# A change to a kernel

A Trainium2 kernel in Tile. Each change is traced through the code before it is run; then its result is given, and at the end why.

## The inputs

From the reference program:

~~~python
D_MODEL = 1024
BATCH = 1
SEQ = 256
DEPTH = 2
N_MIXERS = 2
N_CONV_LAYERS = (DEPTH + 1) // 2
N_MLA_LAYERS = DEPTH // 2
N_DENSE_LAYERS = (DEPTH + 1) // 2
N_MOE_LAYERS = DEPTH // 2
CONV_WIDTH = 3
N_HEADS = 8
QK_NOPE_DIM = 128
QK_ROPE_DIM = 64
QK_HEAD_DIM = QK_NOPE_DIM + QK_ROPE_DIM
V_HEAD_DIM = 128
Q_LORA_RANK = 384
KV_LORA_RANK = 256
ROPE_THETA = 10000.0
Q_BLOCK = 128
D_FF_DENSE = 2816
N_EXPERTS = 8
TOP_K = 2
D_FF_EXPERT = 2048
EPS = 1e-6
DEPTH_2 = 1
CHUNK = 64
MEM_LEN = 256
FOX_HEADS = 8
FOX_HEAD_DIM = 64
FOX_WIDTH = FOX_HEADS * FOX_HEAD_DIM
POOL_WIDTH = D_MODEL - FOX_WIDTH
POOL_WINDOWS = (2, 4, 8, 16)
POOL_GROUPS = len(POOL_WINDOWS)
POOL_GROUP_DIM = POOL_WIDTH // POOL_GROUPS
IN_COLS = 3 * FOX_WIDTH + POOL_WIDTH + FOX_HEADS
MEM_HEADS = 4
MEM_HEAD_DIM = 128
MEM_WIDTH = MEM_HEADS * MEM_HEAD_DIM
D_FF = ((-(-8 * D_MODEL // 3) + 255) // 256) * 256
_drawn_inputs = setup_inputs
def setup_inputs(seed=0):
    out = dict(first_inputs(seed))
    for name, value in second_inputs(seed + 1).items():
        if name != "x":
            out[name + "_2"] = value
    return out
def setup_inputs(seed=0):
    import zlib
    import numpy as np
    out = dict(_drawn_inputs(seed))
    spreads = {}
    factors = {'mla_q_a_norm': 8.0,
     'mla_kv_a_norm': 6.504,
     'mla_q_norm': 8.0,
     'mla_k_norm': 7.701,
     'g_q_fox_2': 6.218,
     'g_k_fox_2': 8.0,
     'g_mem_q_2': 8.0,
     'g_mem_kv_2': 8.0,
     'g_q_mem_2': 8.0,
     'g_k_mem_2': 8.0,
     'g_ffn_2': 8.0}
    for name, (base, spread) in spreads.items():
        noise = np.random.default_rng([zlib.crc32(name.encode()), seed]).standard_normal(out[name].shape)
        drawn = base * np.exp(spread * noise) if base else spread * noise
        out[name] = __import__('jax').numpy.asarray(drawn.astype(out[name].dtype))
    for name, factor in factors.items():
        out[name] = (out[name] * factor).astype(out[name].dtype)
    return out
~~~

## The kernel

This version passes the check below. Parts that the changes do not touch are left out, as marked.

~~~python
import math
from contextlib import ExitStack
import numpy as np
import concourse.bass as bass
import concourse.tile as tile
from concourse import mybir
from concourse.masks import make_identity
from concourse._compat import with_exitstack
F32 = mybir.dt.float32
F32R = mybir.dt.float32r
BF16 = mybir.dt.bfloat16
I32 = mybir.dt.int32
# ... lines 13 to 17 left out
P = 128
D = 1024
S = 256
NT = S // P
KD = D // P
# ... lines 23 to 28 left out
ROPE = 64
QK = NOPE + ROPE
QL = 384
KVL = 256
NE = 8
FE = 2048
CAP = 128
FH = 8
FD = 64
FW = 512
MH = 4
MD = 128
# ... lines 41 to 44 left out
C3 = float(np.float32(TWO_PI - C1 - C2))
RAW, WSP = 4, 3
PIECES = 2
# ... lines 48 to 55 stand in the diff
        self.src, self.cols = src, cols
        self.raw = self.hi = self.lo = None
        self.first = self.last = None
    def __getitem__(self, s):
        return self.hi[:, s], self.lo[:, s]
class Parts:
    def __init__(self, pieces):
        self.pieces = pieces
    def __call__(self, k, s=slice(0, S)):
# ... lines 65 to 67 left out
class Body:
    def __init__(self, ctx, tc, t, out):
# ... lines 70 to 72 left out
        self.raw = ent(tc.tile_pool(name="raw", bufs=RAW))
        self.wsp = ent(tc.tile_pool(name="wsp", bufs=WSP))
        self.act = ent(tc.tile_pool(name="act", bufs=1))
# ... lines 76 to 90 stand in the diff
        self.loaded = done = need = 0
        def piece():
            i, j = done // PIECES, done % PIECES
            while self.loaded <= i:
                self.load(order)
            c = order[i]
            if j == 0:
                c.hi = self.wsp.tile([P, c.cols], F32R, tag="wh", name=f"wh{i}")
                c.lo = self.wsp.tile([P, c.cols], F32R, tag="wl", name=f"wl{i}")
            w = c.cols // PIECES
# ... lines 101 to 121 stand in the diff
        return self.ps.tile([P, 512 if dt == F32 else 1024], dt, tag=tag, name=f"ps{self.n}", bufs=BANKS[tag])
    def buf(self, tag, shape, dt=F32):
        self.n += 1
        return self.act.tile(shape, dt, tag=tag, name=f"{tag}_{self.n}", bufs=TAGS.get(tag, 1 if tag.startswith("row") else 2))
    def split(self, src):
        n = src.shape[-1]
        if n == S:
            both = self.buf("w2", [P, 2, S], F32R)
            hi, lo = both[:, 0], both[:, 1]
        else:
            hi, lo = self.buf("w2", [P, n], F32R), self.buf("w2", [P, n], F32R)
        self.split_to(hi, lo, src)
        return hi, lo
    def split_to(self, hi, lo, src):
        self.nc.scalar.copy(hi, src)
        self.nc.vector.tensor_tensor(lo, src, hi.bitcast(F32), ALU.subtract)
    def mm3(self, ps, a, b, start, stop):
        mm = self.nc.tensor.matmul
        mm(ps, lhsT=a[0], rhs=b[0], start=start, stop=False)
        mm(ps, lhsT=a[1], rhs=b[0], start=False, stop=False)
        mm(ps, lhsT=a[0], rhs=b[1], start=False, stop=stop)
    def row(self, name, n, tag=None):
        r = self.buf(tag or "row" + name, [P, n])
        v = self.t["rows"]
        self.nc.sync.dma_start(r, bass.AP(tensor=v.tensor, offset=v.offset + self.t["off"][name], ap=[[0, P], [1, n]]))
        return r
    def rstd(self, tag, ss, n, width):
        nc = self.nc
        v, r = self.buf(tag + "v", [P, n]), self.buf(tag + "r", [P, n])
# ... lines 151 to 161 stand in the diff
        nc.gpsimd.memset(self.mhalf, -0.5)
    def constants(self):
        nc, c = self.nc, self.const
        self.cols = c.tile([P, 40], F32, name="cols")
        nc.scalar.dma_start(self.cols, self.t["cols"])
# ... lines 167 to 170 left out
        nc.gpsimd.affine_select(self.mask, self.mask, pattern=[[-1, P]], base=0, channel_multiplier=1,
                                compare_op=ALU.is_ge, fill=NEG)
        self.triu = c.tile([P, P], F32, name="triu")
        nc.gpsimd.memset(self.triu, 1.0)
        nc.gpsimd.affine_select(self.triu, self.triu, pattern=[[1, P]], base=0, channel_multiplier=-1,
                                compare_op=ALU.is_ge, fill=0.0)
# ... lines 177 to 187 left out
        raw = c.tile([P, 2, KD, 8], F32, name="nraw")
# ... lines 189 to 193 left out
    def rope_tables(self):
# ... lines 195 to 200 left out
        R = 32
# ... lines 202 to 206 left out
        n = self.buf("ang", [P, NT, R])
        ni = self.buf("ang", [P, NT, R], I32)
# ... lines 209 to 214 left out
        w = self.buf("ang", [P, NT, R])
        a2 = self.buf("ang", [P, NT, R])
        def wrap(dst, src):
            nc.vector.tensor_scalar(w, src, math.pi, -TWO_PI, op0=ALU.is_gt, op1=ALU.mult)
            nc.vector.tensor_add(dst, src, w)
# ... lines 220 to 224 left out
        wrap(ang, ang)
        nc.scalar.activation(self.sin[:, :, R:], ang, AF.Sin)
        nc.scalar.activation(self.cos[:, :, :R], a2, AF.Sin)
# ... lines 228 to 234 stand in the diff
        if nxt:
            nxt.stats(t, n)
# ... lines 237 to 270 stand in the diff
            for n in range(2):
                if start:
                    acc[t, n] = self.bank()
                w = slice(r * D + n * 512, r * D + (n + 1) * 512)
                self.mm3(acc[t, n], (part[0][:, ts], part[1][:, ts]), c[w], start, False)
    def conv(self, norm, nxt):
        nc, t_ = self.nc, self.t
        cin = [self.chunk(t_["conv_in"][i]) for i in range(12)]
        cout = [self.chunk(t_["conv_out"][i]) for i in range(4)]
        feat, got, acc = {}, {}, {}
        def begin():
            for t in range(NT):
# ... lines 283 to 290 stand in the diff
            for h in range(2):
                o = feat[2 * i + h] = b[:, h * S:(h + 1) * S]
                for k in range(KD):
                    w = slice((h * KD + k) * P, (h * KD + k + 1) * P)
                    self.mm3(o, c[w], norm.xT(k), k == 0, k == KD - 1)
            for j in range(KD):
                if 3 * j + 2 in (2 * i, 2 * i + 1):
                    gated(j)
        def gated(j):
            oc, ou, ob = (feat.pop(3 * j + i) for i in range(3))
            cw = self.cols[:, 0:24].rearrange("p (j w) -> p j w", w=3)
            cs, v, y, z = (self.buf("e1", [P, n]) for n in (S, S + 2, S, S))
# ... lines 303 to 307 left out
                nc.vector.scalar_tensor_tensor(y, v[:, q:q + S], cw[:, j, q:q + 1], y, op0=ALU.mult, op1=ALU.add)
            nc.vector.tensor_mul(z, y, ob)
            got[j] = self.split(z)
# ... lines 311 to 317 stand in the diff
                self.add(self.rope_tables if i else self.constants)
            if i in (5, 8):
                d = i // 3 - 1
                self.add(lambda d=d: out(d), cout[d])
        self.close(acc, [(cout[j // 2], j % 2, lambda j=j: got[j]) for j in range(4, 8)], nxt, False)
    def ffn(self, norm, gu0, gu, down, nxt):
        nc = self.nc
        c0 = [self.chunk(gu0[i]) for i in range(4)]
        cu = [self.chunk(gu[i]) for i in range(NF - 4)]
        cd = [self.chunk(down[i]) for i in range(NF // 2)]
        acc, got, rows = {}, {}, {}
        def row_part(i, t):
            if i % 2 == 0:
                rows[i // 2, t] = self.bank()
            for kk in range(4):
                k = 4 * (i % 2) + kk
                self.mm3(rows[i // 2, t], norm.xT(k, slice(t * P, (t + 1) * P)), c0[i][kk * 512:(kk + 1) * 512],
                         k == 0, k == KD - 1)
        def rows_act():
            hs = []
            for t in range(NT):
                sg, h = self.buf("w2", [P, 512]), self.buf("w2", [P, 512])
# ... lines 340 to 342 left out
            rows["h"] = hs
        def rows_turn():
            th, tl = self.buf("n4", [P, 4, S], F32R), self.buf("n4", [P, 4, S], F32R)
            for t in range(NT):
                b = self.bank("t")
                for k in range(4):
                    nc.tensor.transpose(b[:, k * P:(k + 1) * P], rows["h"][t][:, k * P:(k + 1) * P], self.ident)
                ts = slice(t * P, (t + 1) * P)
                self.split_to(th[:, :, ts], tl[:, :, ts], b.rearrange("p (k m) -> p k m", m=P))
            for k in range(4):
                got[k] = th[:, k], tl[:, k]
        def up(j):
            b = self.bank()
            for i in range(2):
                for k in range(KD):
                    w = slice((i * KD + k) * P, (i * KD + k + 1) * P)
                    self.mm3(b[:, i * S:(i + 1) * S], cu[j - 4][w], norm.xT(k), k == 0, k == KD - 1)
            sg, h = self.buf("e1", [P, S]), self.buf("e1", [P, S])
            nc.scalar.activation(sg, b[:, :S], AF.Silu)
            nc.vector.tensor_mul(h, sg, b[:, S:])
            got[j] = self.split(h)
# ... lines 364 to 376 stand in the diff
        self.add(lambda: up(5), cu[1])
        self.add(lambda: out(0), cd[0])
        self.add(lambda: up(6), cu[2])
# ... lines 380 to 386 left out
        self.close(acc, [(cd[j // 2], j % 2, lambda j=j: got[j]) for j in range(2 * d, NF)], nxt, False)
    def rows(self, acc, xT, c, k0, kn, cols, t, start, stop):
        if start:
            acc[t] = self.bank()
        for kk in range(kn):
            k = k0 + kk
            self.mm3(acc[t][:, :cols], xT(k, slice(t * P, (t + 1) * P)), c[kk * cols:(kk + 1) * cols],
                     start and kk == 0, stop and kk == kn - 1)
# ... lines 395 to 406 left out
    def causal_exp(self, bs, scale):
        nc = self.nc
        m, s, r = (self.buf(n, [P, NT, 2]) for n in ("sm", "ss", "sr"))
        ps = [self.buf("w2", [P, 384]) for _ in bs]
# ... lines 411 to 418 left out
        for h, b in enumerate(bs):
            for t, sl in cut:
                nc.scalar.activation(ps[h][:, sl], b[:, sl], AF.Exp, bias=m[:, t, h:h + 1],
                                     scale=1.0 if scale is None else scale[:, t, h:h + 1], accum_out=s[:, t, h:h + 1])
# ... lines 423 to 442 left out
    def mla(self, norm, nxt, other):
# ... lines 444 to 447 left out
        ck = [self.chunk(t_["w_ukv"][i], 2 * 512) for i in range(4)]
        co = [self.chunk(t_["w_o"][i]) for i in range(4)]
        g, st = {}, {}
        accq, acckv, acc = {}, {}, {}
        def begin():
            for name, n, key in (("q_norm", QK, "q"), ("k_norm", QK, "k"), ("q_a", QL, "qa"), ("kv_a", KVL, "kva")):
                g[key] = self.row(name, n)
        def prepare():
            g["ch"], g["cl"] = self.buf("c6", [P, 5, S], F32R), self.buf("c6", [P, 5, S], F32R)
            g["kr"], g["ssr"] = self.buf("kr", [P, NT, ROPE]), self.buf("ssr", [P, NT])
        def latent(t, b, n, k0, gain):
            ss, dn, hn = self.buf("lss", [P, 1]), self.buf("q", [P, QL]), self.buf("q", [P, QL])
# ... lines 460 to 464 left out
        def kv_latent(t):
            b = acckv[t]
            g["tkv", t] = latent(t, b, KVL, 3, g["kva"])
            nc.scalar.activation(self.buf("w2", [P, QL])[:, :ROPE], b[:, KVL:320], AF.Square,
                                 accum_out=g["ssr"][:, t:t + 1])
            kg = self.buf("kg", [P, 1, ROPE])
            nc.vector.tensor_mul(kg[:, 0], b[:, KVL:320], g["k"][:, NOPE:])
            self.rope(g["kr"][:, t:t + 1, None, :], kg[:, :, None, :], slice(t, t + 1), 1)
# ... lines 473 to 520 left out
        def turn(c):
            d = st[c]
            br = self.bank("t")
            for i, rope in enumerate(d["rope"]):
                for t in range(NT):
                    nc.tensor.transpose(br[:, i * S + t * P:i * S + (t + 1) * P], rope[:, t].rearrange("p h d -> p (h d)"),
                                        self.ident)
            dr = self.buf("w2", [P, 2, S])
            nc.scalar.copy(dr.rearrange("p h s -> p (h s)"), br)
            out = []
            for src, cp in ((d.pop("q"), nc.vector.tensor_copy), (d.pop("k"), nc.scalar.copy)):
                b = self.bank("t")
                for t in range(NT):
                    for h in range(2):
                        nc.tensor.transpose(b[:, h * S + t * P:h * S + (t + 1) * P], src[:, t, h, :NOPE], self.ident)
                dd = self.buf("w2", [P, 2, S])
                cp(dd.rearrange("p h s -> p (h s)"), b)
                out.append(dd)
            d["qT"], d["kT"] = out
            d["rT"] = dr
        def scores(c):
            d = st[c]
            rs = [slice(h * ROPE, (h + 1) * ROPE) for h in range(2)]
# ... lines 544 to 549 left out
        def values(c):
# ... lines 551 to 556 left out
            hs = slice(2 * c, 2 * c + 2)
            self.split_to(g["oh"][:, hs], g["ol"][:, hs], o.rearrange("p (h s) -> p h s", s=S))
        def out(c):
            for r in range(2):
                self.project(acc, co[c], r, (g["oh"][:, 2 * c + r], g["ol"][:, 2 * c + r]), c == 0 and r == 0)
        self.add(begin)
        A = lambda i, t: self.add(lambda: self.rows(acckv, norm.xT, ca[i], 4 * i, 4, 320, t, i == 0, i == 1), ca[i])
# ... lines 564 to 574 stand in the diff
        self.add(lambda: g["tkv", 1]())
        B(1, 1)
        self.add(lambda: q_latent(1))
        step = dict(
            K=lambda c: self.add(lambda: keys(c), ck[c]), Q=lambda c: self.add(lambda: queries(c), cq[c]),
            R=lambda c: self.add(lambda: rotate(c)), U=lambda c: self.add(lambda: unit(c)),
# ... lines 581 to 587 stand in the diff
    def transposed(self, src, nk, xh, xl, t):
        b = self.bank("t")
        for k in range(nk):
            self.nc.tensor.transpose(b[:, k * P:(k + 1) * P], src[:, k * P:(k + 1) * P], self.ident)
        ts = slice(t * P, (t + 1) * P)
        self.split_to(xh[:, :nk, ts], xl[:, :nk, ts], b[:, :nk * P].rearrange("p (k m) -> p k m", m=P))
    def rope(self, dst, src, ts, nh):
        nc = self.nc
        R = ROPE // 2
        nt = ts.stop - ts.start
        cos, sin = self.cos[:, ts, None, :], self.sin[:, ts, None, :]
        tmp = self.buf("e1", [P, nt, nh, ROPE])
        nc.vector.tensor_mul(dst, src, cos.to_broadcast([P, nt, nh, ROPE]))
        nc.vector.tensor_mul(tmp[:, :, :, :R], src[:, :, :, R:], sin[:, :, :, :R].to_broadcast([P, nt, nh, R]))
        nc.vector.tensor_mul(tmp[:, :, :, R:], src[:, :, :, :R], sin[:, :, :, R:].to_broadcast([P, nt, nh, R]))
        nc.vector.tensor_add(dst, dst, tmp)
    def moe(self, norm, nxt, other):
        nc, t_ = self.nc, self.t
        g = {}
        def narrow(t):
            ts = slice(t * P, (t + 1) * P)
            b = self.bank()
            for k in range(KD):
                xh, xl = norm.xT(k, ts)
                nc.tensor.matmul(b[:, :16], lhsT=xh, rhs=self.router[:, k], start=k == 0, stop=False)
                nc.tensor.matmul(b[:, :8], lhsT=xl, rhs=self.router[:, k, :8], start=False, stop=k == KD - 1)
            return b
        def route(t):
            if t == 0:
                g["mask"], g["gate"] = self.buf("rm", [P, NT, NE], BF16), self.buf("rg", [P, NT, NE])
            mask, gate = g["mask"], g["gate"]
            b = g["l", t]
            l2, l, p, m, s = (self.buf("r" + n, [P, NE]) for n in ("l2", "l", "p", "mx", "s"))
            nc.scalar.copy(l2, b[:, 8:16])
            nc.vector.tensor_add(l, l2, b[:, :8])
            nc.vector.tensor_reduce(m[:, 0:1], l, axis=AX.X, op=ALU.max, negate=True)
            nc.scalar.activation(p, l, AF.Exp, bias=m[:, 0:1], accum_out=s[:, 0:1])
            nc.vector.reciprocal(s[:, 1:2], s[:, 0:1])
            nc.vector.tensor_scalar(p, p, s[:, 1:2], None, op0=ALU.mult)
            top, idx, idf, k1 = self.buf("rt", [P, 8]), self.buf("ri", [P, 8], U32), self.buf("rf", [P, 8]), self.buf("rk", [P, 8])
            nc.vector.max(top, p)
            nc.vector.max_index(idx, top, p)
            nc.vector.tensor_copy(idf, idx)
            nc.vector.tensor_scalar(k1, self.iota[:, :NE], idf[:, 0:1], None, op0=ALU.is_equal)
            nc.vector.scalar_tensor_tensor(mask[:, t], self.iota[:, :NE], idf[:, 1:2], k1, op0=ALU.is_equal, op1=ALU.add)
            nc.vector.tensor_add(s[:, 2:3], top[:, 0:1], top[:, 1:2])
            nc.vector.reciprocal(s[:, 3:4], s[:, 2:3])
            nc.vector.scalar_tensor_tensor(gate[:, t], p, s[:, 3:4], mask[:, t], op0=ALU.mult, op1=ALU.mult)
        def rank():
# ... lines 637 to 652 left out
        def overflow():
            most = nc.values_load(g["cnt"][0:1, 0:1], min_val=0, max_val=S)
            with self.tc.If(most > CAP):
# ... lines 656 to 678 stand in the diff
        cin = [self.chunk(t_["w_in"][i]) for i in range(6)]
        cpin = [self.chunk(t_["w_pin"][i]) for i in range(2)]
        cpool = self.chunk(t_["w_pool"], 512)
        co = [self.chunk(t_["w_out"][i]) for i in range(4)]
        g, acc = {}, {}
        acs = [{}, {}, {}]
        def begin():
# ... lines 686 to 689 left out
        def forget(t):
            ts = slice(t * P, (t + 1) * P)
            b = self.bank("t")
            for k in range(KD):
                xh, xl = norm.xT(k, ts)
                nc.tensor.matmul(b[:, :16], lhsT=xh, rhs=self.wf[:, k], start=k == 0, stop=False)
                nc.tensor.matmul(b[:, :8], lhsT=xl, rhs=self.wf[:, k, :8], start=False, stop=k == KD - 1)
# ... lines 697 to 720 left out
        def proj(i, ci, t):
            self.rows(acs[i], norm.xT, cin[2 * i + ci], 4 * ci, 4, FW, t, ci == 0, ci == 1)
        def square(i, t):
            av = acs[i][t].rearrange("p (h d) -> p h d", d=FD)
            sq, ss = self.buf("w2", [P, FH, FD]), self.buf("fss", [P, FH])
            qg = g["qg", i, t] = self.buf("w2", [P, FH, FD])
            nc.scalar.activation(sq, av, AF.Square)
            nc.vector.tensor_mul(qg, av, g["qk"[i]][:, None, :].to_broadcast([P, FH, FD]))
            nc.vector.tensor_reduce(ss, sq, axis=AX.X, op=ALU.add)
            g["r", i, t] = self.rstd("f", ss, FH, FD)
# ... lines 731 to 767 left out
        def turn(hp):
            out = []
            for i, cp in ((0, nc.vector.tensor_copy), (1, nc.scalar.copy)):
                bb = self.bank("t")
                for h in range(2):
                    for t in range(NT):
                        nc.tensor.transpose(bb[:W, h * S + t * P:h * S + (t + 1) * P], g["qk", i, t][:, 2 * hp + h],
                                            self.ident)
                d = self.buf("w2", [P, 2, S])
                cp(d[:W].rearrange("p h s -> p (h s)"), bb[:W])
                out.append(d)
            g["T", hp] = out
# ... lines 780 to 786 left out
        def values(hp):
# ... lines 788 to 791 left out
            for h in range(2):
                oo = o[:, h * S:(h + 1) * S]
                self.causal_values(oo, g["v"][:, :, hp * P:(hp + 1) * P], pT[h])
                ps = slice(h * FD, (h + 1) * FD)
                self.split_to(g["fh"][ps, hp], g["fl"][ps, hp], oo[ps])
        def part(j):
            return (g["zh"][:, j], g["zl"][:, j]) if j < 4 else (g["fh"][:, j - 4], g["fl"][:, j - 4])
        def out(d):
            for r in range(2):
                self.project(acc, co[d], r, part(2 * d + r), d == 0 and r == 0)
# ... lines 802 to 817 stand in the diff
                    self.add(lambda: (square(1, 0), square(1, 1)))
                if i == 2 and ci == 0:
                    self.add(lambda: (unit(1, 0), unit(1, 1), sums()))
        self.add(lambda: (vals(0), vals(1)))
        step = dict(
            G=lambda q: self.add(lambda: pooled(q), cpin[q // 2]), M=lambda q: self.add(lambda: mapped(q), cpool),
            T=lambda c: self.add(lambda: turn(c)), S=lambda c: self.add(lambda: scores(c)),
            X=lambda c: self.add(lambda: exp(c)), Y=lambda c: self.add(lambda: pturn(c)),
            V=lambda c: self.add(lambda: values(c)), O=lambda d: self.add(lambda: out(d), co[d]))
        for w in FOX_ORDER.split():
            step[w[0]](int(w[1:]))
# ... lines 829 to 835 stand in the diff
        pieces = [(0, 3, "q"), (3, 3, "q"), (6, 2, "w2")]
        return Norm(self, "g_mem_kv", rows, pieces, "n4"), load
    def mem_rows(self, acc, out, gain, t):
        nc = self.nc
        if gain is None:
            nc.scalar.copy(out[:, t].rearrange("p h d -> p (h d)"), acc[t])
            return
        av = acc[t].rearrange("p (h d) -> p h d", d=MD)
        sq, ss, qg = self.buf("w2", [P, MH, MD]), self.buf("mss", [P, MH]), self.buf("w2", [P, MH, MD])
        nc.scalar.activation(sq, av, AF.Square)
        nc.vector.tensor_mul(qg, av, gain[:, None, :].to_broadcast([P, MH, MD]))
        nc.vector.tensor_reduce(ss, sq, axis=AX.X, op=ALU.add)
        r = self.rstd("m", ss, MH, MD)
        nc.vector.tensor_mul(out[:, t], qg, r[:, :, None].to_broadcast([P, MH, MD]))
    def mem_turn(self, src, tag):
        nc = self.nc
        d = self.buf(tag, [P, MH, S])
# ... lines 853 to 859 left out
    def mem(self, norm, nxt):
        nc, t_ = self.nc, self.t
        ck = [self.chunk(t_["w_mem"][i]) for i in range(2)]
        cv = [self.chunk(t_["w_mem"][2 + i]) for i in range(2)]
        cq = [self.chunk(t_["w_mem"][4 + i]) for i in range(2)]
        co = [self.chunk(t_["mem_out"][i]) for i in range(2)]
        g, acc = {}, {}
        ak, av, aq = {}, {}, {}
        mn, load = self.mem_norm()
        def begin():
# ... lines 870 to 877 left out
        def exp(c):
# ... lines 879 to 881 left out
            for h, b in enumerate(bs):
                nc.vector.tensor_reduce(m[:, h], b, axis=AX.X, op=ALU.max, negate=True)
            for h, b in enumerate(bs):
# ... lines 885 to 890 left out
        def pturn(h):
# ... lines 892 to 896 left out
            pT = g["pT", h] = self.buf("w2", [P, NT, S])
            nc.scalar.copy(pT.rearrange("p i s -> p (i s)"), b)
        def values(h):
            o = self.bank("t")[:, :S]
            pT = g.pop(("pT", h))
# ... lines 902 to 924 stand in the diff
            g["v"] = self.buf("vm", [P, NT, MH, MD])
            for t in range(NT):
# ... lines 927 to 939 stand in the diff
                    g["qr"] = self.buf("n4", [P, NT, MH, MD])
                self.mem_rows(aq, g["qr"], g["q"], t)
            self.add(lambda: q(0))
            A(1, 1)
            self.add(lambda: q(1))
            def qturn():
                g["qT"] = self.mem_turn(g["qr"], "n4")
            self.add(qturn)
            for h in range(MH):
# ... lines 949 to 951 left out
            for h in range(MH):
# ... lines 953 to 956 left out
            self.close(acc, [(co[j // 2], j % 2, lambda j=j: g["o", j]) for j in range(4)], nxt, True)
        return pre, main
class Norm:
    def __init__(self, body, gain, x, pieces, tag):
        self.b, self.name, self.x, self.tag = body, gain, x, tag
        self.cut = pieces or [(0, 4, "x8"), (4, 4, "x8")]
        self.whole = pieces is None
        self.h, self.ss, self.g = {}, {}, None
# ... lines 965 to 971 stand in the diff
            self.ss[t] = b.buf("nss", [P, 2])
        b.nc.scalar.activation(b.buf("w2", [P, 512]), self.rows(t)[:, n * 512:(n + 1) * 512], AF.Square,
                               accum_out=self.ss[t][:, n:n + 1])
    def scale(self, t):
        b, nc = self.b, self.b.nc
        ss = self.ss[t]
        v, w, r = (b.buf(n, [P, 1]) for n in ("nv", "nw", "nr"))
        nc.vector.tensor_add(v, ss[:, 0:1], ss[:, 1:2])
        nc.vector.tensor_scalar(w, v, 1.0 / D, EPS, op0=ALU.mult, op1=ALU.add)
        nc.gpsimd.tensor_tensor(r, w, b.mhalf[:, :1], ALU.pow)
        h = self.h[t] = b.buf(self.tag, [P, D])
        for n in range(2):
            s = slice(n * 512, (n + 1) * 512)
            nc.vector.scalar_tensor_tensor(h[:, s], self.rows(t)[:, s], r, self.g[:, s], op0=ALU.mult, op1=ALU.mult)
    def turn(self, t):
        b, nc = self.b, self.b.nc
        if t == 0:
            if self.whole:
                h, l = b.buf("x8", [P, KD, S], F32R), b.buf("x8", [P, KD, S], F32R)
                self.pieces = [(k0, n, h[:, k0:k0 + n], l[:, k0:k0 + n]) for k0, n, _ in self.cut]
            else:
                self.pieces = [(k0, n, b.buf(tag, [P, n, S], F32R), b.buf(tag, [P, n, S], F32R))
                               for k0, n, tag in self.cut]
            self.xT = Parts(self.pieces)
        for k0, n, h, l in self.pieces:
            b.transposed(self.h[t][:, k0 * P:(k0 + n) * P], n, h, l, t)
class Experts:
    def __init__(self, body, h, pos, gate, chunks, norm=None, g=None):
        self.b, self.h, self.pos, self.gate, self.chunks, self.norm, self.g = body, h, pos, gate, chunks, norm, g
# ... lines 1001 to 1003 left out
    def select(self, e):
        b, nc = self.b, self.b.nc
        self.bind()
        sel = b.buf("sel", [P, NT, CAP])
# ... lines 1008 to 1010 left out
    def gather(self, a, k0):
        b, nc = self.b, self.b.nc
        sel, gh, gl = a
        ps = b.bank("t")
        for k in range(4):
            o = ps[:, k * P:(k + 1) * P]
            for t in range(NT):
                nc.tensor.matmul(o, lhsT=self.h[t][:, (k0 + k) * P:(k0 + k + 1) * P], rhs=sel[:, t],
                                 start=t == 0, stop=t == NT - 1)
        b.split_to(gh[:, k0:k0 + 4], gl[:, k0:k0 + 4], ps.rearrange("p (k m) -> p k m", m=P))
    def back(self, a):
        b, nc = self.b, self.b.nc
        ps = b.bank("t")
        for t in range(NT):
            nc.tensor.transpose(ps[:, t * P:(t + 1) * P], a[0][:, t], b.ident)
        back = b.buf("e1", [P, S], F32R)
        nc.scalar.copy(back, ps[:, :S])
        return back
    def product(self, acc, c, k0, a, n_k):
        for kk in range(2):
            k = k0 + kk
# ... lines 1032 to 1042 stand in the diff
        return h
    def turn(self, h, th, tl, k0, n):
        b, nc = self.b, self.b.nc
        ps = b.bank("t")
        for k in range(4):
            nc.tensor.transpose(ps[:, k * P:(k + 1) * P], h[n][:, k * P:(k + 1) * P], b.ident)
        ks = slice(k0 + 4 * n, k0 + 4 * n + 4)
        b.split_to(th[:, ks], tl[:, ks], ps.rearrange("p (k m) -> p k m", m=P))
    def result(self, y):
        return [self.b.split(y[n]) for n in range(2)]
    def combine(self, e, ys, back, t, n):
        b, nc = self.b, self.b.nc
        ps = b.bank("t")
        bt = back[:, t * P:(t + 1) * P]
        nc.tensor.matmul(ps, lhsT=bt, rhs=ys[n][0], start=True, stop=False)
        nc.tensor.matmul(ps, lhsT=bt, rhs=ys[n][1], start=False, stop=True)
        xs = b.x[:, t, n * 512:(n + 1) * 512]
# ... lines 1060 to 1066 stand in the diff
            s["next"] = self.select(0)
            for k0 in (0, 4):
                self.gather(s["next"], k0)
            s["back"] = self.back(s["next"])
        def work(e, i):
            c = self.chunks[24 * e + i]
            if i == 0:
                s["th"], s["tl"] = (b.buf("x8", [P, FE // P, CAP], F32R) for _ in range(2))
                s["a"] = s["next"][1:]
            if i % 4 == 0 and i < 20:
                s["acc"] = self.two()
                s["gu"] = s.get("gu", [])[-1:] + [s["acc"]]
            if i < 16:
                self.product(s["acc"], c, 2 * (i % 4), s["a"], KD)
            else:
                self.product(s["acc"], c, 2 * (i - 16), (s["th"], s["tl"]), FE // P)
        def side(e, i):
            if e and 1 <= i <= 4:
                self.combine(*s["late"], (i - 1) % 2, (i - 1) // 2)
            if i in (7, 15):
                s["h"] = self.act(*s["gu"])
            if i in (9, 10):
                self.turn(s["h"], s["th"], s["tl"], 0, i - 9)
            if i in (17, 18):
                self.turn(s["h"], s["th"], s["tl"], 8, i - 17)
            if e + 1 < NE:
# ... lines 1093 to 1096 left out
                if i == 14:
                    s["back", e + 1] = self.back(s["next"])
            if i == 23:
                s["late"] = (e, self.result(s["acc"]), s["back", e] if e else s["back"])
        b.add(begin)
# ... lines 1102 to 1107 stand in the diff
                if nxt:
# ... lines 1109 to 1120 stand in the diff
            at = [24 * e]
# ... lines 1122 to 1163 stand in the diff
            b.add(norms[i + 1].gain)
    stages = [
        lambda n, x: b.conv(n, x),
        lambda n, x: b.ffn(n, t["ffn_gu0"], t["ffn_gu"], t["ffn_down"], x),
        lambda n, x: b.mla(n, x, pre if upto > 5 else None),
        lambda n, x: b.moe(n, x, pre if upto > 5 else None),
# ... lines 1170 to 1173 left out
    for i, s in enumerate(stages[:upto]):
        gain(i)
        s(norms[i], norms[i + 1])
    b.run()
def cols_moving(w, kpc, n0=0, n1=None):
    w = w[:, n0:n1]
# ... lines 1180 to 1184 left out
def pack(i):
# ... lines 1186 to 1188 left out
    rows, at = [], 0
# ... lines 1190 to 1204 left out
    cols = np.zeros((P, 40), np.float32)
# ... lines 1206 to 1209 left out
    order = [f for j in range(KD) for f in (KD + j, 2 * KD + j, j)]
# ... lines 1211 to 1234 left out
    narrow = np.stack([i["moe_router"][0], w[:, 4 * FW:]])
# ... lines 1236 to 1264 left out
~~~

## The check

Each version is built for the chip and then run in the instruction-level simulator with its race detector on. The run must end, and the outputs must be finite and agree with the reference within bounds. A version can fail by a data race, a semaphore race, a deadlock, NaN or inf, wrong values, a read of memory that it has not written, or a refusal by the build. The simulator fills memory that was never written with NaN and refuses most reads of bytes that still belong to an earlier tile. Tile gives a tile its slot at its first write; tiles of one tag take their slots in the order in which the code first writes them, while other ready work may be reordered; a deadlock over slots is found when the kernel is built.

## Change 1, to the kernel above

~~~diff
--- before.py
+++ after.py
@@ -48,8 +48,8 @@
 AHEAD = 2, 2
 TAGS = dict(x8=2, n4=4, g4=1, c6=2, e1=6, q=4, w2=12, mk=1, vm=1, sel=2, kr=1, ssr=1, ang=4)
 BANKS = dict(b=6, t=2)
-MLA_ORDER = ("K0 L0 K1 L1 Q0 R0 Q1 U0 K2 T0 R1 U1 S0 X0 Q2 T1 Y0 S1 X1 R2 U2 V0 K3 T2 Y1 Q3 S2 X2 R3 U3 V1 O0 "
-             "T3 Y2 S3 X3 V2 O1 N0 Y3 V3 N1")
+MLA_ORDER = ("K0 L0 K1 L1 Q0 R0 Q1 U0 K2 T0 R1 U1 S0 X0 Q2 T1 Y0 S1 X1 R2 U2 V0 K3 T2 Y1 Q3 S2 X2 R3 U3 V1 O0 N0 "
+             "T3 Y2 S3 X3 N1 V2 O1 Y3 N2 V3 N3 N4")
 FOX_ORDER = "T0 S0 G0 X0 G1 T1 Y0 M0 S1 V0 X1 G2 T2 Y1 M1 S2 V1 X2 G3 T3 Y2 M2 S3 V2 X3 O0 M3 Y3 O1 V3"
 class Chunk:
     def __init__(self, src, cols):
@@ -76,15 +76,14 @@
         self.ps = ent(tc.tile_pool(name="ps", bufs=1, space=PSUM))
         self.n = 0
         self.steps = []
-        self.ahead = AHEAD
     def chunk(self, src, cols=2048):
         return Chunk(src, cols)
-    def add(self, fn, *chunks):
+    def add(self, fn, *chunks, rate=None):
         for c in chunks:
             if c.first is None:
                 c.first = len(self.steps)
             c.last = len(self.steps)
-        self.steps.append((fn, chunks, self.ahead))
+        self.steps.append((fn, chunks, AHEAD[1] if rate is None else rate))
     def run(self):
         order = list(dict.fromkeys(c for _, chunks, _ in self.steps for c in chunks))
         at = {c: i for i, c in enumerate(order)}
@@ -101,21 +100,27 @@
             w = slice(j * w, (j + 1) * w)
             self.split_to(c.hi[:, w], c.lo[:, w], c.raw[:, w])
             return done + 1
-        for s, (fn, chunks, (ahead, rate)) in enumerate(self.steps):
+        def fill(n):
+            nonlocal done
+            for _ in range(n):
+                i = done // PIECES
+                if i < min(len(order), need + AHEAD[0]) and (done % PIECES or i < WSP or order[i - WSP].last < s):
+                    done = piece()
+        self.fill = fill
+        for s, (fn, chunks, rate) in enumerate(self.steps):
             need = max([need] + [at[c] + 1 for c in chunks])
             while done < need * PIECES:
                 done = piece()
-            for _ in range(rate):
-                i = done // PIECES
-                if i < min(len(order), need + ahead) and (done % PIECES or i < WSP or order[i - WSP].last < s):
-                    done = piece()
+            fill(rate)
             while self.loaded < min(done // PIECES + RAW, len(order)):
                 self.load(order)
             fn()
     def load(self, order):
         c = order[self.loaded]
         c.raw = self.raw.tile([P, c.cols], F32, tag="raw", name=f"raw{self.loaded}")
-        self.nc.sync.dma_start(c.raw, c.src)
+        w = c.cols // (1 if self.loaded else PIECES)
+        for j in range(0, c.cols, w):
+            self.nc.sync.dma_start(c.raw[:, j:j + w], c.src[:, j:j + w])
         self.loaded += 1
     def bank(self, tag="b", dt=F32):
         self.n += 1
@@ -151,11 +156,13 @@
         nc.vector.tensor_scalar(v, ss, 1.0 / width, EPS, op0=ALU.mult, op1=ALU.add)
         nc.gpsimd.tensor_tensor(r, v, self.mhalf[:, :n], ALU.pow)
         return r
-    def setup(self):
+    def setup(self, gain):
         nc, c = self.nc, self.const
         self.x = c.tile([P, NT, D], F32, name="x")
         for t in range(NT):
             nc.sync.dma_start(self.x[:, t], self.t["x"][t * P:(t + 1) * P])
+            if t == 0:
+                gain()
         self.ident = c.tile([P, P], F32, name="ident")
         make_identity(nc, self.ident)
         self.mhalf = c.tile([P, 16], F32, name="mhalf")
@@ -228,7 +235,7 @@
         nc.vector.tensor_copy(self.cos[:, :, R:], self.cos[:, :, :R])
         nc.vector.tensor_scalar(self.sin[:, :, :R], self.sin[:, :, R:], -1.0, None, op0=ALU.mult)
     def norm(self, gain, tag="n4"):
-        return Norm(self, gain, self.x, None, tag)
+        return Norm(self, gain, None, None, tag)
     def residual(self, acc, t, n, nxt):
         xs = self.x[:, t, n * 512:(n + 1) * 512]
         self.nc.vector.tensor_add(xs, xs, acc[t, n])
@@ -237,34 +244,40 @@
         elif n == 1:
             self.nc.sync.dma_start(self.out[t * P:(t + 1) * P], self.x[:, t])
     def close(self, acc, work, nxt, first):
-        chunks = list(dict.fromkeys(c for c, _, _ in work))
-        def tile_(t, n):
+        def tile_(t, n, part):
             ts = slice(t * P, (t + 1) * P)
             if (t, n) not in acc:
                 acc[t, n] = self.bank()
-            for i, (c, r, get) in enumerate(work):
+            for c, r, get in part:
                 w = slice(r * D + n * 512, r * D + (n + 1) * 512)
                 h, l = get()
+                i = [w[:2] for w in work].index((c, r))
                 self.mm3(acc[t, n], (h[:, ts], l[:, ts]), c[w], first and i == 0, i == len(work) - 1)
         def t0():
-            tile_(0, 0)
-            tile_(0, 1)
+            tile_(0, 0, work)
+            tile_(0, 1, work)
             self.residual(acc, 0, 0, nxt)
             self.residual(acc, 0, 1, nxt)
             if nxt:
                 nxt.scale(0)
         def t1a():
-            tile_(1, 0)
+            tile_(1, 0, work)
+            self.residual(acc, 1, 0, nxt)
+        def t1b():
+            tile_(1, 1, work[:2])
             if nxt:
                 nxt.turn(0)
-            self.residual(acc, 1, 0, nxt)
-        def t1b():
-            tile_(1, 1)
+        def t1c():
+            tile_(1, 1, work[2:])
             self.residual(acc, 1, 1, nxt)
             if nxt:
+                self.fill(2)
                 nxt.scale(1)
-        for f in (t0, t1a, t1b):
-            self.add(f, *chunks)
+        chunks = list(dict.fromkeys(c for c, _, _ in work))
+        self.add(t0, *chunks)
+        self.add(t1a, *chunks, rate=0)
+        self.add(t1b, *chunks, rate=0)
+        self.add(t1c, *dict.fromkeys(c for c, _, _ in work[2:]), rate=0)
     def project(self, acc, c, r, part, start):
         for t in range(NT):
             ts = slice(t * P, (t + 1) * P)
@@ -283,8 +296,10 @@
                 for n in range(2):
                     norm.stats(t, n)
                 norm.scale(t)
-            for t in range(NT):
-                norm.turn(t)
+                if t == 0:
+                    norm.turn(0)
+            self.fill(1)
+            norm.turn(1)
         def features(i):
             c = cin[i]
             b = self.bank("b" if i % 3 != 1 else "t")
@@ -311,7 +326,7 @@
         def out(d):
             for r in range(2):
                 self.project(acc, cout[d], r, got.pop(2 * d + r), d == 0 and r == 0)
-        self.add(begin)
+        self.add(begin, rate=0)
         for i in range(12):
             self.add(lambda i=i: features(i), cin[i])
             if i in (0, 4):
@@ -364,13 +379,16 @@
         def out(d):
             for r in range(2):
                 self.project(acc, cd[d], r, got.pop(2 * d + r), d == 0 and r == 0)
-        self.add(lambda: row_part(0, 0), c0[0])
-        self.add(lambda: norm.turn(1))
-        self.add(lambda: row_part(1, 0), c0[1])
-        self.add(lambda: row_part(0, 1), c0[0])
-        self.add(lambda: row_part(1, 1), c0[1])
-        for i in (2, 3):
-            self.add(lambda i=i: (row_part(i, 0), row_part(i, 1)), c0[i])
+        R = lambda i, t: self.add(lambda: row_part(i, t), c0[i])
+        R(0, 0)
+        R(1, 0)
+        self.add(lambda: norm.turn(1), rate=0)
+        R(2, 0)
+        R(0, 1)
+        R(1, 1)
+        R(2, 1)
+        R(3, 0)
+        R(3, 1)
         self.add(rows_act)
         self.add(lambda: up(4), cu[0])
         self.add(rows_turn)
@@ -564,11 +582,12 @@
         B = lambda i, t: self.add(lambda: self.rows(accq, norm.xT, cb[i], 4 * i, 4, 384, t, i == 0, i == 1), cb[i])
         A(0, 0)
         A(1, 0)
-        self.add(lambda: (norm.turn(1), prepare(), kv_latent(0)))
+        self.add(lambda: (prepare(), kv_latent(0)), rate=0)
+        B(0, 0)
+        self.add(lambda: norm.turn(1), rate=0)
         A(0, 1)
         A(1, 1)
         self.add(lambda: kv_latent(1))
-        B(0, 0)
         B(1, 0)
         self.add(lambda: (q_latent(0), g["tkv", 0]()))
         B(0, 1)
@@ -581,7 +600,7 @@
             T=lambda c: self.add(lambda: turn(c)), S=lambda c: self.add(lambda: scores(c)), X=lambda c: self.add(lambda: exp(c)),
             Y=lambda c: self.add(lambda: pturn(c)), V=lambda c: self.add(lambda: values(c)),
             O=lambda c: self.add(lambda: out(c), co[c]), L=lambda t: self.add(lambda: g["tq", t]()),
-            N=lambda i: self.add(*other[i]) if other else None)
+            N=lambda i: self.add(*other[f"N{i}"], rate=0) if other else None)
         for w in MLA_ORDER.split():
             step[w[0]](int(w[1:]))
         self.close(acc, [(co[j // 2], j % 2, lambda j=j: (g["oh"][:, j], g["ol"][:, j])) for j in range(4, 8)], nxt, False)
@@ -656,23 +675,20 @@
                 pos2 = self.buf("rpos2", [P, NT, NE])
                 nc.vector.tensor_scalar(pos2, g["pos"], -float(CAP), None, op0=ALU.add)
                 Experts(self, norm.h, pos2, g["gate"], None).slow()
-        extra = lambda i: self.add(*other[i]) if other else None
+        extra = lambda w: self.add(*other[w]) if other else None
         self.add(lambda: g.update({("l", 0): narrow(0)}))
-        self.add(lambda: route(0))
-        extra(2)
-        self.add(lambda: norm.turn(1))
-        extra(3)
-        self.add(lambda: g.update({("l", 1): narrow(1)}))
-        self.add(lambda: route(1))
-        extra(4)
-        extra(5)
-        self.add(rank)
-        extra(6)
-        extra(7)
-        extra(8)
-        self.add(overflow)
+        extra("k00")
+        self.add(lambda: norm.turn(1), rate=0)
+        self.add(lambda: route(0), rate=0)
+        extra("k01")
+        self.add(lambda: g.update({("l", 1): narrow(1)}), rate=0)
+        self.add(lambda: route(1), rate=0)
+        extra("k10")
+        extra("k11")
+        self.add(rank, rate=0)
+        self.add(overflow, rate=0)
         chunks = [self.chunk(t_["moe"][i]) for i in range(24 * NE)]
-        Experts(self, None, None, None, chunks, norm, g).plan(nxt)
+        Experts(self, None, None, None, chunks, norm, g).plan(nxt, other)
     def fox(self, norm, nxt):
         nc, t_ = self.nc, self.t
         W = FD + 2
@@ -802,16 +818,20 @@
         A = lambda i, ci, t: self.add(lambda: proj(i, ci, t), cin[2 * i + ci])
         self.add(begin)
         A(0, 0, 0)
-        self.add(lambda: norm.turn(1))
         A(0, 1, 0)
+        self.add(lambda: norm.turn(1), rate=0)
+        A(1, 0, 0)
+        self.add(lambda: square(0, 0))
         A(0, 0, 1)
-        self.add(lambda: square(0, 0))
         A(0, 1, 1)
         self.add(lambda: square(0, 1))
         self.add(lambda: (forget(0), forget(1)))
         for i in (1, 2):
             for ci in range(2):
-                self.add(lambda i=i, ci=ci: (proj(i, ci, 0), proj(i, ci, 1)), cin[2 * i + ci])
+                if i == 1 and ci == 0:
+                    A(1, 0, 1)
+                else:
+                    self.add(lambda i=i, ci=ci: (proj(i, ci, 0), proj(i, ci, 1)), cin[2 * i + ci])
                 if i == 1 and ci == 0:
                     self.add(lambda: (unit(0, 0), unit(0, 1), decay()))
                 if i == 1 and ci == 1:
@@ -829,7 +849,7 @@
         self.close(acc, [(co[j // 2], j % 2, lambda j=j: part(j)) for j in range(4, 8)], nxt, False)
     def mem_norm(self):
         nc = self.nc
-        rows = {}
+        rows = [None] * NT
         def load(t):
             rows[t] = self.buf("n4", [P, D])
             nc.sync.dma_start(rows[t], self.t["mem"][t * P:(t + 1) * P])
@@ -902,23 +922,19 @@
             for i in range(NT):
                 nc.tensor.matmul(o, lhsT=g["v"][:, i, h], rhs=pT[:, i], start=i == 0, stop=i == NT - 1)
             g["o", h] = self.split(o)
-        def n0():
+        def rows():
             begin()
             for t in range(NT):
                 load(t)
             mn.g = self.row("g_mem_kv", D, "n4")
-            for t in range(NT):
-                for n in range(2):
-                    mn.stats(t, n)
-                mn.scale(t)
-        def n1():
-            for t in range(NT):
-                mn.turn(t)
-        def project(ac, c, i):
-            for t in range(NT):
-                self.rows(ac, mn.xT, c[i], 4 * i, 4, 512, t, i == 0, i == 1)
+        def scale(t):
+            for n in range(2):
+                mn.stats(t, n)
+            mn.scale(t)
+        def project(ac, c, i, t):
+            self.rows(ac, mn.xT, c[i], 4 * i, 4, 512, t, i == 0, i == 1)
         def kout():
-            g["kr"] = self.buf("n4", [P, NT, MH, MD])
+            g["kr"] = self.buf("vm", [P, NT, MH, MD])
             for t in range(NT):
                 self.mem_rows(ak, g["kr"], g["k"], t)
         def vout():
@@ -927,13 +943,17 @@
                 self.mem_rows(av, g["v"], None, t)
         def kturn():
             g["kT"] = self.mem_turn(g["kr"], "mk")
-        pre = [(n0,), (n1,), (lambda: project(ak, ck, 0), ck[0]), (lambda: project(ak, ck, 1), ck[1]), (kout,),
-               (lambda: project(av, cv, 0), cv[0]), (lambda: project(av, cv, 1), cv[1]), (vout,), (kturn,)]
+        pre = {"N0": (rows,), "N1": (lambda: scale(0),), "N2": (lambda: scale(1),),
+               "N3": (lambda: mn.turn(0),), "N4": (lambda: mn.turn(1),), "kout": (kout,), "vout": (vout,), "kturn": (kturn,)}
+        for i in range(2):
+            for t in range(NT):
+                pre[f"k{i}{t}"] = (lambda i=i, t=t: project(ak, ck, i, t)), ck[i]
+                pre[f"v{i}{t}"] = (lambda i=i, t=t: project(av, cv, i, t)), cv[i]
         def main():
             A = lambda i, t: self.add(lambda: self.rows(aq, norm.xT, cq[i], 4 * i, 4, 512, t, i == 0, i == 1), cq[i])
             A(0, 0)
-            self.add(lambda: norm.turn(1))
             A(1, 0)
+            self.add(lambda: norm.turn(1), rate=0)
             A(0, 1)
             def q(t):
                 if t == 0:
@@ -965,7 +985,7 @@
     def gain(self):
         self.g = self.b.row(self.name, D, "g4")
     def rows(self, t):
-        return self.x[t] if isinstance(self.x, dict) else self.x[:, t]
+        return self.x[t] if self.x else self.b.x[:, t]
     def stats(self, t, n):
         b = self.b
         if n == 0:
@@ -1032,11 +1052,11 @@
             for n in range(2):
                 w = slice(kk * D + n * 512, kk * D + (n + 1) * 512)
                 self.b.mm3(acc[n], (a[0][:, k], a[1][:, k]), c[w], k == 0, k == n_k - 1)
-    def act(self, g, u):
+    def act(self, g, u, to=None):
         b, nc = self.b, self.b.nc
         h = []
         for n in range(2):
-            sg, hn = b.buf("w2", [P, 512]), b.buf("w2", [P, 512])
+            sg, hn = [w[:, n] for w in to] if to else [b.buf("w2", [P, 512]) for _ in range(2)]
             nc.scalar.activation(sg, g[n], AF.Silu)
             nc.vector.tensor_mul(hn, sg, u[n])
             h.append(hn)
@@ -1060,7 +1080,7 @@
         nc.vector.scalar_tensor_tensor(xs, ps, self.gate[:, t, e:e + 1], xs, op0=ALU.mult, op1=ALU.add)
     def two(self):
         return [self.b.bank(), self.b.bank()]
-    def plan(self, nxt):
+    def plan(self, nxt, other):
         b = self.b
         s = {}
         def begin():
@@ -1102,6 +1122,8 @@
         for e in range(NE):
             for i in range(24):
                 b.add(lambda e=e, i=i: (work(e, i), side(e, i)), self.chunks[24 * e + i])
+                if other and 24 * e + i in (2, 4):
+                    b.add(*other["kout" if i == 2 else "kturn"])
         def last(t):
             for n in range(2):
                 self.combine(*s["late"], t, n)
@@ -1109,12 +1131,16 @@
                     nxt.stats(t, n)
             if nxt:
                 nxt.scale(t)
-                if t:
-                    nxt.turn(0)
             else:
                 b.nc.sync.dma_start(b.out[t * P:(t + 1) * P], b.x[:, t])
-        for t in range(NT):
-            b.add(lambda t=t: last(t))
+        extra = lambda *ws: [b.add(*other[w]) for w in ws if other]
+        extra("v00", "v01")
+        b.add(lambda: last(0), rate=0)
+        b.add(lambda: last(1), rate=0)
+        extra("v10")
+        if nxt:
+            b.add(lambda: nxt.turn(0), rate=0)
+        extra("v11", "vout")
     def slow(self):
         b, nc = self.b, self.b.nc
         for e in range(NE):
@@ -1122,42 +1148,42 @@
             def product(acc, a, n_k):
                 for c in range(n_k // 2):
                     for kk in range(2):
-                        for n in range(2):
-                            w = slice(kk * D + n * 512, kk * D + (n + 1) * 512)
-                            raw = b.buf("w2", [P, 512])
+                        k = 2 * c + kk
+                        for n in range(4):
+                            w = slice(kk * D + n * S, kk * D + (n + 1) * S)
+                            raw = b.buf("e1", [P, S])
                             nc.sync.dma_start(raw, b.t["moe"][at[0]][:, w])
-                            hi, lo = b.buf("w2", [P, 512], F32R), b.buf("w2", [P, 512], F32R)
+                            hi, lo = b.buf("e1", [P, S], F32R), b.buf("e1", [P, S], F32R)
                             b.split_to(hi, lo, raw)
-                            k = 2 * c + kk
-                            ah, al = a(k)
-                            b.mm3(acc[n], (ah, al), (hi, lo), k == 0, k == n_k - 1)
+                            o = acc[n // 2][:, n % 2 * S:(n % 2 + 1) * S]
+                            b.mm3(o, (a[0][:, k], a[1][:, k]), (hi, lo), k == 0, k == n_k - 1)
                     at[0] += 1
             sel = self.select(e)
             for k0 in (0, 4):
                 self.gather(sel, k0)
             back = self.back(sel)
-            gh, gl = sel[1:]
             th, tl = (b.buf("x8", [P, FE // P, CAP], F32R) for _ in range(2))
             for half in range(2):
                 g, u = self.two(), self.two()
-                product(g, lambda k: (gh[:, k], gl[:, k]), KD)
-                product(u, lambda k: (gh[:, k], gl[:, k]), KD)
-                h = self.act(g, u)
+                product(g, sel[1:], KD)
+                product(u, sel[1:], KD)
+                h = self.act(g, u, [b.buf(tag, [P, 2, 512]) for tag in ("mk", "vm")])
                 for n in range(2):
                     self.turn(h, th, tl, 8 * half, n)
             y = self.two()
-            product(y, lambda k: (th[:, k], tl[:, k]), FE // P)
-            ys = self.result(y)
+            product(y, (th, tl), FE // P)
+            hi, lo = (b.buf("n4", [P, 2, 512], F32R) for _ in range(2))
+            for n in range(2):
+                b.split_to(hi[:, n], lo[:, n], y[n])
             for t in range(NT):
                 for n in range(2):
-                    self.combine(e, ys, back, t, n)
+                    self.combine(e, [(hi[:, n], lo[:, n]) for n in range(2)], back, t, n)
 def run_body(ctx, tc, t, out, upto):
     b = Body(ctx, tc, t, out)
     ctx.enter_context(tc.manual_schedule())
-    b.setup()
     names = ["norm_mix0", "norm_ffn0", "norm_mix1", "norm_ffn1", "g_mix", "g_mem_q", "g_ffn"]
     norms = [b.norm(n, "c6" if n == "norm_ffn1" else "n4") for n in names[:upto]] + [None]
-    norms[0].gain()
+    b.setup(norms[0].gain)
     pre, mem = b.mem(norms[5] if upto > 5 else None, norms[6] if upto > 6 else None)
     def gain(i):
         if norms[i + 1]:
~~~

### Trace

1. Hunks in order, without judgement.
 - MLA_ORDER: N0 to N4 are spread out; N3 and N4 end the list.
 - `add`/`run`/`fill`: a `rate` per step, and `fill` callable from inside a step (tags raw, wh, wl).
 - `load`: two DMAs for the first raw tile, one for each later tile.
 - `setup(gain)`, `norm(... None ...)`, `rows(t)`: the gain row is loaded early (g4) and x is looked up late.
 - `close`: four steps; the group of acc[1,1] is split around `nxt.turn(0)`.
 - conv, ffn, mla, moe, fox, mem: `norm.turn(1)` and row products are reordered (x8, b banks).
 - mem: `pre` becomes a dict; kr moves from n4 to vm; k and v projections go by (i, t).
 - Experts: `kout` and `kturn` come after chunks 2 and 4, the v steps at the end; `slow` moves from w2 to e1, mk, vm and n4, and writes half-banks.

2. `fill` and names. It reads `need`, `s` and `order` from `run`, and `nonlocal done` makes the assignment reach `run`. At step 0, need = 0 and done = 0. Step 0 is the `gain` of norms[1] at the default rate of 2, so `fill(1)` in `begin`, the step after it, takes i = 1 < min(len, 0+2) with i < WSP, and half a chunk is split; `piece` finds it loaded, because the load loop ran before `fn()`. In t1c, `fill(2)` needs `order[i - WSP].last < s`. The chunk of work[:2] has last = t1b, and t1c reads only work[2:]. `gain` runs in `setup` after x[:,0] is issued and needs only t["rows"], t["off"] and the act pool. Norms are made before `setup`, but `self.b.x` is read at call time, and `[None] * NT` is truthy, so mem still reads its own rows.

3. `load`: for the first tile w = cols/2, so 2048 gives 1024, and for the others w = cols, so the range covers the row exactly. Each half of the first tile is written by one DMA, and `piece` reads halves of the same width. Tile makes the semaphores.

4. `close`: could a wrong index break start or stop? The comprehension's `w` is local to it, chunks compare by identity, and each (c, r) is unique. For conv's four entries i runs 0..3; the first call on acc[1,1] does 0 and 1, the second 2 and 3, with stop at 3. mem's first=True gives start at i=0 only. Transposes between go to "t" banks, so the open group's bits in its own "b" bank stay. `turn(0)` follows `scale(0)` from t0.

5. Weight slots, WSP = 3. ffn keeps c0[0], c0[1], c0[2] live up to R(0,1); c0[3] replaces c0[0] at R(1,1), after its last use. mla keeps ca0, ca1, cb0, and cb1 comes after A(0,1). fox keeps cin0, cin1, cin2, and cin3 comes after the last use of cin0. The t=1 products all follow `norm.turn(1)`, and the early ones read only t=0 columns. ffn opens four row banks of six.

6. mem pieces. N0 takes n4 for rows0, rows1 and g; N1 takes the fourth for h0; N2's h1 uses rows0's slot, free after `scale(0)`. N3 needs all four q tiles and two w2, now held until v11. Does q lock up in the experts? The printed expert code asks for no q; lines 1001 to 1010, which give gh and gl their tags, are left out and are not guessed at. w2 has 12 slots: 2 held, 4 for `act`, 4 for `result`, 4 short-lived in `kout` at expert 0 before any `act`. Slots come from the free pool, so a long-held tile does not stop the others from turning over.

7. kr in vm (1 slot, [P,2,4,128] = 4 KiB): kout writes after chunk 2, kturn reads after chunk 4 and fills mk, and vout writes vm at the end. `slow` uses mk and vm earlier, in `overflow`, so each single slot is free again. mk is [P,4,256], the same 4 KiB as [P,2,512].

8. Banks: ak[0] and ak[1] are now open across `overflow`. `slow` takes g and u, 4 more, making 6 of 6; y follows their release. Expert 0 has 2 + 2 at kout, before i = 4 asks for two more. At the end av takes two while y has been read by `result`, and combine uses "t".

9. End of plan: `last(0)` and `last(1)` scale, then `nxt.turn(0)` takes both x8 slots after the last product read th and tl at i = 23. v10 and v11 read mn.xT, still live. cv now comes after all moe chunks in `order`, since first use sets the order.

10. `slow`, e1 with 6 slots: back holds one, raw, hi and lo use three, so two remain. n4 takes hi and lo after gh and gl are last read. Its matmuls: `o = acc[n // 2][:, n % 2 * S:(n % 2 + 1) * S]` with `k == 0` as start, and n inside the loop over k. At k=0, n=0 three matmuls fill columns 0..255. At k=0, n=1 start is set for columns 256..511 of the same bank. By the Trainium skill's PSUM page, a first_mm clears the written bits of the whole 2 KiB bank, other columns included. At k=1, n=0 start=False meets clear bits and overwrites, so the k=0 term of the left half is lost. Elsewhere (`features`, `up`) one half finishes before the other starts, so only `slow` has two groups open in one bank.

11. Correcting the weight of step 10: this is a real fault, but it sits under `with self.tc.If(most > CAP)`. 256 tokens with two experts each give 512 entries over 8 experts, 64 on average, against CAP = 128. The listed factors scale no router weight and not norm_ffn1, so one expert taking more than 128 of 256 tokens looks unlikely. With the branch untaken those matmuls are built but not executed, and each is a legal instruction of at most 512 columns.

12. Weighing: every schedule and slot traced on the executed path closes. The one definite fault is the half-bank accumulation in `slow`, which by the PSUM page would give wrong values on a chip if an expert overflows. The riskiest executed access is the mem pieces held in q and w2 across all experts, closed by the w2 count of step 6 and, for q, only as far as printed lines show. The forecast is that it passes, with the half-bank fault next if overflow runs and a slot deadlock after that.

Verdict before the run: it passes the check (chance of passing: 73 in 100).

### Result

The version deadlocked.

~~~text
DeadlockException: Deadlock detected!
Tile ps522_4339 (needed by I-4302, BassTileConditionalBlock from kernel.py::674) is waiting for a slot of tag 'b' of pool 'ps' (bufs=6); only 2 of that tag's slots are held (by ps483_4138, ps497_4190), but this control-flow block can't start until as many are free as its body uses.
If the tiles on a line above must be live at the same time, raise bufs= for their tag or give some of them another tag.
  line 1287, in kernel: with tile.TileContext(nc) as tc:
~~~

## Trying a fix

The message stops the `tc.If` block: its body wants tag 'b', six slots, while ps483_4138 and ps497_4190 hold two. By the counter these are the banks opened by `extra("k00")` and `extra("k01")`, which now stay open until `kout`, after expert chunk 2. Step 8 counted only live tiles, 2 + 4 = 6. The block instead must have its whole use free at entry. `slow` asks `self.two()` five times per expert, ten fresh tiles, 80 over eight experts, which likely rotate through all six slots; four are free. Moving `kout` ahead of `overflow` would hold `vm`, which `slow` needs. So `slow` must name only four banks, taken once and reused. The half-bank start of step 10, a separate slip in these products, is mended too.

~~~diff
--- before.py
+++ after.py
@@ -1144,4 +1144,5 @@
     def slow(self):
         b, nc = self.b, self.b.nc
+        banks = self.two() + self.two()
         for e in range(NE):
             at = [24 * e]
@@ -1157,5 +1158,6 @@
                             b.split_to(hi, lo, raw)
                             o = acc[n // 2][:, n % 2 * S:(n % 2 + 1) * S]
-                            b.mm3(o, (a[0][:, k], a[1][:, k]), (hi, lo), k == 0, k == n_k - 1)
+                            b.mm3(o, (a[0][:, k], a[1][:, k]), (hi, lo), k == 0 and n % 2 == 0,
+                                  k == n_k - 1 and n % 2 == 1)
                     at[0] += 1
             sel = self.select(e)
@@ -1165,5 +1167,5 @@
             th, tl = (b.buf("x8", [P, FE // P, CAP], F32R) for _ in range(2))
             for half in range(2):
-                g, u = self.two(), self.two()
+                g, u = banks[:2], banks[2:]
                 product(g, sel[1:], KD)
                 product(u, sel[1:], KD)
@@ -1171,5 +1173,5 @@
                 for n in range(2):
                     self.turn(h, th, tl, 8 * half, n)
-            y = self.two()
+            y = banks[:2]
             product(y, (th, tl), FE // P)
             hi, lo = (b.buf("n4", [P, 2, 512], F32R) for _ in range(2))
~~~

The body now holds exactly four 'b' tiles, so two open k banks plus four make six. Reuse adds only waits of new products on `act` or the split that read the old sums. One start per bank leaves the right half's bits clear, so its first product overwrites. The main risk is another tag: the memory pieces hold w2 and q across the block, and the left-out lines of `select` might use one. A later slot fault may also have been hidden. Chance of passing: 77 in 100.

The patched version passed the check.

The run confirms that `overflow` can start with both k banks open; the patched version was not run on a chip. It cures the fault for the check and keeps the change's order, giving up `slow`'s turnover through spare banks. "`slow` must name only four banks" is too strong: `kout` could precede `overflow` if `act` left `vm`. "Exactly four" assumed no 'b' tile in lines 1001 to 1010. The start/stop hunk was not tested alone.

## Why change 1 failed

The rule is the message's own: the block "can't start until as many are free as its body uses". Four slots were free, so the body's number exceeded four; whether it was five or six is not printed. The block also waited for `kout`, which stands behind it. Before the change `extra(4)`, `kout`, and `extra(7)`, `vout`, preceded `overflow`, so neither `ak` nor `av` stayed open across it.

On a chip. The build stops while the instructions are being ordered, so no program exists and nothing reaches a chip.

The trace in hindsight. Step 8 went wrong: "`slow` takes g and u, 4 more, making 6 of 6; y follows their release." It assumed that a conditional block takes and returns banks one by one, as straight code does. The block is scheduled as one unit. The printed code showed two open `ak` banks read only after `self.add(overflow, rate=0)`, and ten 'b' tiles per expert against four free slots; that should have left the step open. Step 12 then ranked a slot deadlock last, and its "every schedule and slot traced on the executed path closes" did not hold.

Step 10's fault holds by the Trainium skill's PSUM page. The patched version mends it: only the left half's first product has start, and the right half's finds its bits clear and overwrites. Nothing printed says whether a run took the branch, so neither the fault's effect nor its mending is shown by the results.

To carry over. When a change leaves a tile live across a Tile control-flow block whose body uses the same tag of the same pool, compare the slots left free with what the whole block asks for before it starts, not with the tiles live at one moment inside it.
